# A change to a kernel

A Trainium2 kernel in raw Bass. Each change is traced through the code before it is run; then its result is given, and at the end why.

## The inputs

From the reference program:

~~~python
D_MODEL = 1024
BATCH = 1
SEQ = 512
DEPTH = 1
ATT_HEADS = 8
ATT_HEAD_DIM = 64
ATT_WIDTH = ATT_HEADS * ATT_HEAD_DIM
ROPE_FRACTION_DIV = 4
ATT_ROPE_DIM = ATT_HEAD_DIM // ROPE_FRACTION_DIV
ROPE_THETA = 500000.0
IDX_HEADS = 4
IDX_DIM = 64
IDX_ROPE_DIM = IDX_DIM // ROPE_FRACTION_DIV
TOPK_MAX = 256
Q_BLOCK = 128
RET_HEADS = 4
RET_QK_DIM = 64
RET_V_DIM = 128
RET_QK_WIDTH = RET_HEADS * RET_QK_DIM
RET_V_WIDTH = RET_HEADS * RET_V_DIM
RET_CHUNK = 128
RET_THETA = 10000.0
MIX_WIDTH = ATT_WIDTH + RET_V_WIDTH
SPLITS = (ATT_WIDTH, ATT_WIDTH, ATT_WIDTH, ATT_WIDTH,
          IDX_HEADS * IDX_DIM, IDX_DIM, IDX_HEADS,
          RET_QK_WIDTH, RET_QK_WIDTH, RET_V_WIDTH, RET_V_WIDTH)
IN_WIDTH = 4 * ATT_WIDTH + IDX_HEADS * IDX_DIM + IDX_DIM + IDX_HEADS + 2 * RET_QK_WIDTH + 2 * RET_V_WIDTH
EPS = 1e-6
kernel_name = "hymba_dsa_retention_gated_layer"
_drawn_inputs = setup_inputs
def setup_inputs(seed: int = 0) -> dict:
    key = jax.random.key(seed)
    kx, kg, kin, kout, kf = jax.random.split(key, 5)
    x = jax.random.normal(kx, (BATCH, SEQ, D_MODEL), jnp.float32)
    norm_gain = 1.0 + 0.02 * jax.random.normal(kg, (DEPTH, D_MODEL), jnp.float32)
    w_in = jax.random.normal(kin, (DEPTH, D_MODEL, IN_WIDTH), jnp.float32) * (D_MODEL ** -0.5)
    w_out = jax.random.normal(kout, (DEPTH, MIX_WIDTH, D_MODEL), jnp.float32) * (MIX_WIDTH ** -0.5)
    final_gain = 1.0 + 0.02 * jax.random.normal(kf, (D_MODEL,), jnp.float32)
    return {"x": x, "norm_gain": norm_gain, "w_in": w_in, "w_out": w_out, "final_gain": final_gain}
def setup_inputs(seed=0):
    import zlib
    import numpy as np
    out = dict(_drawn_inputs(seed))
    spreads = {}
    factors = {'norm_gain': 2.987, 'final_gain': 2.874}
    for name, (base, spread) in spreads.items():
        noise = np.random.default_rng([zlib.crc32(name.encode()), seed]).standard_normal(out[name].shape)
        drawn = base * np.exp(spread * noise) if base else spread * noise
        out[name] = __import__('jax').numpy.asarray(drawn.astype(out[name].dtype))
    for name, factor in factors.items():
        out[name] = (out[name] * factor).astype(out[name].dtype)
    return out
~~~

## The kernel

This version passes the check below. Parts that the changes do not touch are left out, as marked.

~~~python
from contextlib import ExitStack
import numpy as np
import concourse.bass as bass
from concourse import mybir
F32 = mybir.dt.float32
F32R = mybir.dt.float32r
ALU = mybir.AluOpType
ACT = mybir.ActivationFunctionType
P = 128
SEQ, D_MODEL = 512, 1024
MT = SEQ // P
KT = D_MODEL // P
HEADS, HD = 8, 64
ATT_W = HEADS * HD
# ... lines 15 to 18 left out
RH, RQK, RV = 4, 64, 128
# ... lines 20 to 23 left out
TAKEN = -3e38
NEVER = -2e38
IDX_W = IDX_HEADS * IDX_DIM + IDX_DIM + IDX_HEADS
BASE = 4 * ATT_W
CHUNKS = [("idx", BASE, IDX_W), ("q", 0, ATT_W), ("k", ATT_W, ATT_W), ("v", 2 * ATT_W, ATT_W),
# ... lines 29 to 32 left out
NCH = len(CHUNKS)
CW = 512
OUT_CH = D_MODEL // CW
# ... lines 36 to 40 left out
GROUPS = NCH * MT
OUT_PIECES = [(m, n * CW, CW) for n in range(OUT_CH) for m in range(MT)]
OUT_PIECES[-1:] = [(MT - 1, D_MODEL - CW + w, CW // 2) for w in (0, CW // 2)]
OUT_GROUPS = len(OUT_PIECES)
LEFT = 5 * P
# ... lines 46 to 52 stand in the diff
ROUNDS = TOPK // 8
WARM_UP = 9
BY_K = 2
TAB_WIDTHS = [("att_cos", MT * ROPE_HALF), ("att_sin", MT * 2 * ROPE_HALF),
              ("ret_cos", MT * RET_HALF), ("ret_sin", MT * 2 * RET_HALF), ("decay", RH * P),
              ("xi", 2 * P), ("zeta", RH), ("g_chunk", 2), ("causal", P)]
# ... lines 59 to 66 left out
def tables():
# ... lines 68 to 88 left out
    put("zeta", (np.exp(log_g[:, None] * (P - 1.0 - i)[None, :]) * RQK ** -0.5).T)
    put("g_chunk", np.repeat(np.exp(log_g * P).reshape(2, 2), RQK, axis=1).T)
    put("causal", np.where(i[None, :] <= i[:, None], 0.0, MASKED))
    return t
def first_chunk(x, norm_gain, w_in):
    x = x[0].reshape(SEQ, KT, P).transpose(2, 1, 0)
    w = w_in[0][:, BASE:BASE + IDX_W].reshape(KT, P, IDX_W).transpose(1, 0, 2)
    both = np.concatenate([x, w], axis=2).reshape(P, KT * FIRST_ROW)
    return np.concatenate([norm_gain[0].reshape(KT, P).T, both], axis=1)
def unit_source(u, w_in, w_out):
    c = u // QS
    if c < NCH:
        _, c0, w = CHUNKS[c]
        src = w_in[0]
    else:
        c0, w, src = CW * (c - NCH), CW, w_out[0]
    k0 = KQ * (u % QS)
    return src[k0 * P:(k0 + KQ) * P, c0:c0 + w].rearrange("(k p) c -> p k c", p=P), w
def splits_at(slot):
# ... lines 108 to 120 stand in the diff
        n = min(4 if g <= 9 else 3 if g <= 15 else 2, ROUNDS * (MT - 1) - done)
        done += n
    return range(done - n, done) if slot >= TOPK0 else range(0)
def transposed(g):
    c = g // MT
    if g < 0 or g >= GROUPS or c not in (0, 1, 2, C_RQK):
        return None
    return g if c < 3 else g - MT
def hymba_layer(nc, x, w_in, w_out, final_gain, table, first, out):
    with ExitStack() as ctx:
        def sb(name, shape, dt=F32):
            return ctx.enter_context(nc.sbuf_tensor(name, shape, dt))
        def sem(name):
            return ctx.enter_context(nc.semaphore(name))
        tab = sb("tab", [P, TAB_W])
        ident_t = sb("ident_t", [P, P])
        ident = ident_t[:, :]
        xT_hi = sb("xT_hi", [P, KT, SEQ], F32R)
        xT_lo = sb("xT_lo", [P, KT, SEQ], F32R)
        w_raw = sb("w_raw", [P, RAW, KQ * CW])
        w_hi = sb("w_hi", [P, RING, KQ * CW], F32R)
# ... lines 142 to 147 left out
        with nc.sbuf_tensor("idx_z", [P, MT, IDX_ROW], F32) as idx_z:
# ... lines 149 to 155 left out
        v_att = sb("v_att", [P, MT, ATT_W])
# ... lines 157 to 159 left out
        keys = [None] + [sb(f"keys{b}", [P, (b + 1) * P]) for b in range(1, MT)]
# ... lines 161 to 163 left out
        probs = [work[:, 0:2, :], prob_odd[:, :, :]]
        probT = work[:, 2:4, :]
# ... lines 166 to 172 left out
        x_rows = [v_ret[:, 0:2, :], v_ret[:, 2:4, :], v_att[:, 0:2, :], v_att[:, 2:4, :]]
        x_rows = [t.rearrange("p a c -> p (a c)") for t in x_rows]
        th = sb("th", [P, CW])
        tmp = sb("tmp", [P, CW])
        rope_a, rope_b = th, tmp
        st_sb = sb("st_sb", [P, RH * P])
        q_pad = sb("q_pad", [P, 2, 2, P])
        half_rstd_row = sb("half_rstd_row", [P, SEQ])
        state = zt[:, :, :].rearrange("p n (a e) -> p n a e", a=2)
# ... lines 182 to 191 stand in the diff
        x_again = retT[:, 0:4, :]
        fgain = retT[:, 4:6, :].rearrange("p a c -> p (a c)")
        bank = [ctx.enter_context(nc.psum_tensor(f"bank{i}", [P, 512], F32)) for i in range(8)]
        proj_ps, score_ps, trans_ps, att_ps, mid_ps = bank[0:2], bank[2:4], bank[4:6], bank[6], bank[7]
# ... lines 196 to 216 left out
        klo_done, q_hi_done, q_rest_done, q_lo_done, qk_done, max_done, negmax_done, exp_done = sems(
            "klo_done q_hi_done q_rest_done q_lo_done qk_done max_done negmax_done exp_done")
        rden_done, p_scaled = sems("rden_done p_scaled")
        pt_done, pt_evac, pv_done, y_stashed, att_mixed = sems(
# ... lines 221 to 230 left out
        def T(name):
            lo, hi = TAB[name]
            return tab[:, lo:hi]
# ... lines 234 to 258 left out
        block = ctx.enter_context(nc.Block())
        def cols(b):
            return (b + 1) * P
        @block.sync
        def _(sp):
# ... lines 264 to 291 left out
            sp.dma_start(x_again[:, 0, :], x[0, 0:P, 0:CW]).then_inc(again_in[0], 16)
            sp.dma_start(fgain, final_gain.rearrange("(a d) -> a d", a=1).broadcast_to([P, D_MODEL])).then_inc(fgain_in, 16)
            for i in range(1, OUT_CH * MT):
# ... lines 295 to 298 left out
                sp.dma_start(x_again[:, i % 4, :], x[0, m * P:(m + 1) * P, n * CW:(n + 1) * CW]).then_inc(again_in[i % 4], 16)
# ... lines 300 to 305 left out
        def _(pe):
# ... lines 307 to 309 left out
            def first_products(u, kk):
# ... lines 311 to 327 left out
                for m in range(MT):
                    mm = pe.matmul(z_bank(m)[:, 0:IDX_W], xT_hi[:, k, m * P:(m + 1) * P], split_unit(w_lo, u)[:, kk, :],
                                   start=False, stop=False)
                return mm
            def last_products(u, m):
                o, t = z_bank(m)[:, 0:IDX_W], slice(m * P, (m + 1) * P)
                for kk in range(KQ):
# ... lines 335 to 337 left out
                    mm = pe.matmul(o, xT_lo[:, k, t], split_unit(w_hi, u)[:, kk, :], start=False, stop=k == KT - 1)
                mm.then_inc(proj_done, 1)
            def proj(g, q):
# ... lines 341 to 346 left out
                if q == 0:
# ... lines 348 to 355 left out
                    elif g >= GROUPS + 2:
                        pe.wait_ge(h_added, g - 2 - GROUPS + 1)
# ... lines 358 to 364 left out
                for kk in range(KQ):
# ... lines 366 to 368 left out
                    if c == C_AG:
# ... lines 370 to 372 left out
                        mm = pe.matmul(o, hi[:, kk, e], xT_lo[:, k, :], start=False, stop=last)
# ... lines 374 to 376 left out
                    mm = pe.matmul(o, xl, hi[:, kk, c0:c0 + w], start=False, stop=last)
                if q == QS - 1:
                    mm.then_inc(proj_done, 1)
                elif m == MT - 1:
                    mm.then_inc(w_used, 1)
            def transpose_group(g):
# ... lines 383 to 392 left out
                for j in range(4):
                    mm = pe.transpose(mid_ps[:, j * P:(j + 1) * P], zt[:, g % 2, j * P:(j + 1) * P], ident)
                mm.then_inc(t_done, 1)
            def transpose_index(m):
# ... lines 397 to 401 left out
                for j in range(3):
                    mm = pe.transpose(idx_t_ps(m)[:, j * P:(j + 1) * P], idx_z[:, m, j * P:(j + 1) * P], ident)
                mm.then_inc(t_done, 1)
            def index_logits(b):
                if b == 1:
                    pe.wait_ge(idx_lo_done, MT)
                for h in range(IDX_HEADS):
# ... lines 409 to 413 left out
                    q, o = idx_q[:, h, b * P:(b + 1) * P], idx_ps[h][:, 0:cols(b)]
                    pe.matmul(o, q, idx_kh[:, 0:cols(b)], start=True, stop=False)
                    pe.matmul(o, q, idx_kl[:, 0:cols(b)], start=False, stop=True).then_inc(idx_mm, 1)
            def turn_rstd():
                pe.wait_ge(rstd_spread, 1)
                pe.wait_ge(t_evac, 3 * MT)
                pe.wait_ge(klo_done, MT)
# ... lines 421 to 462 stand in the diff
                pe.wait_ge(t_evac, 4 * MT)
                pe.wait_ge(q_padded, 2 * (n + 1))
                if n >= 1:
                    pe.wait_ge(y_ret_psum, n)
                for p in range(2):
                    mm = pe.matmul(mid_ps[:, 2 * p * P:2 * (p + 1) * P], krT[:, p, n * P:(n + 1) * P],
                                   q_pad[:, p, :, :], start=True, stop=True)
                mm.then_inc(st_mm, 1)
            def ret_kv(n):
                pe.wait_ge(st_evac, n + 1)
                pe.wait_ge(kz_done, n + 1)
                for h in range(RH):
                    r = 64 * (h % 2)
                    mm = pe.matmul(mid_ps[r:r + 64, (h // 2) * RV:(h // 2 + 1) * RV],
                                   kz[:, n, h * RQK:(h + 1) * RQK], v_ret[:, n, h * RV:(h + 1) * RV],
                                   start=True, stop=True)
                mm.then_inc(kv_mm, 1)
            def ret_out(n):
                pe.wait_ge(st_evac, n + 1)
                pe.wait_ge(state_step, RH * min(n + 1, MT - 1))
                for p in range(2):
# ... lines 484 to 486 left out
                    for h in (2 * p, 2 * p + 1):
                        mm = pe.matmul(mid_ps[:, h * RV:(h + 1) * RV], st_sb[:, h * P:(h + 1) * P],
                                       v_ret[:, n, h * RV:(h + 1) * RV], start=(n == 0), stop=(n == 0 or h % 2 == 1))
# ... lines 490 to 496 stand in the diff
                    e = ATT_W + j * P
                    mm = pe.transpose(trans_ps[1][:, j * P:(j + 1) * P], mix[:, m, e:e + P], ident)
                mm.then_inc(mixT_mm, 1)
# ... lines 500 to 506 left out
            for g in range(MT, GROUPS + OUT_GROUPS):
# ... lines 508 to 514 left out
                if 0 <= g - (GROUPS - 1) < MT:
                    transpose_mix(g - (GROUPS - 1))
                if g >= MT + 2:
                    transpose_group(g - 2)
                if g == ATT0 - 1:
                    turn_rstd()
                if MT + 2 <= g <= 2 * MT:
                    index_logits(g - MT - 1)
                proj(g, 2)
                proj(g, 3)
                if g == MT + 1:
# ... lines 526 to 539 stand in the diff
                        pe.wait_ge(qx_done, MT - 1)
                    ret_out(n)
        @block.scalar
        def _(act):
            def split_hi(u):
# ... lines 545 to 552 left out
                act.activation(split_unit(w_hi, u), raw_unit(u), ACT.Copy).then_inc(whi_done, 1)
            def x_hi(k):
                act.activation(xT_hi[:, k, :], xT_raw[k], ACT.Copy, scale=gain[:, k:k + 1]).then_inc(xhi_done, 1)
            def square_x(m):
# ... lines 557 to 559 left out
                act.activation(squares[0], x_rows[m], ACT.Square, scale=D_MODEL ** -0.5,
                               accum_out=ssq[:, m:m + 1]).then_inc(sq_act, 1)
            act.wait_ge(ident_done, 1)
            act.activation(half_rstd_row[:, 0:1], ident[:, 0:1], ACT.Exp).then_inc(warmed, 1)
            def first_hi(u, kk):
                act.activation(split_unit(w_hi, u)[:, kk, :], raw_unit(u)[:, kk, :], ACT.Copy).then_inc(whi_done if kk else whi_first[u], 1)
# ... lines 566 to 576 left out
            def project_out(g):
                c, m = g // MT, g % MT
                act.wait_ge(proj_done, g + 1)
                if c == 0:
                    k0, k1 = 4 * IDX_DIM, 5 * IDX_DIM
                    act.activation(idx_z[:, m, 0:k1], z_bank(g)[:, 0:k1], ACT.Copy)
                    act.activation(idx_z[:, m, k1:IDX_ROW], z_bank(g)[:, k0:IDX_W], ACT.Copy).then_inc(z_done, 1)
# ... lines 584 to 586 left out
                src = z_bank(g)
                scale = rstd[:, m:m + 1]
                i = transposed(g)
                if i is not None:
# ... lines 591 to 594 left out
                    act.activation(zt[:, g % 2, :], src[:, :], ACT.Copy, scale=scale).then_inc(z_done, 1)
                elif c in (C_V, C_RV):
                    dst = (v_att if c == C_V else v_ret)[:, m, :]
                    act.activation(dst, src[:, :], ACT.Copy, scale=scale).then_inc(z_done, 1)
                else:
# ... lines 600 to 609 left out
                    else:
                        act.activation(th[:, :], src[:, :], ACT.Tanh, scale=half_rstd[:, m:m + 1]).then_inc(tanh_done, 1)
            def transposed_out(g):
# ... lines 613 to 618 left out
                if c == 0:
# ... lines 620 to 623 left out
                    act.activation(idx_kh[:, t], ps[:, 2 * P:3 * P], ACT.Copy).then_inc(t_evac, 1)
# ... lines 625 to 633 left out
                src = mid_ps[:, :].rearrange("p (a t) -> p a t", a=4)
                dst = {1: qT, C_RQK: retT[:, 0:4, :]}[c][:, :, t]
                act.activation(dst, src, ACT.Copy).then_inc(t_evac, 1)
            def relus(b):
                for h in range(IDX_HEADS):
# ... lines 639 to 642 left out
                    act.activation(work[:, h, 0:cols(b)], idx_ps[h][:, 0:cols(b)], ACT.Relu).then_inc(relu_done, 1)
            def round_q(b, dst, r, hh):
                return act.activation(dst[r:r + 64, hh::2, :], qT[64 * hh:64 * hh + 64, :, b * P:(b + 1) * P], ACT.Copy)
            def block_q_hi(b):
                if b:
                    act.wait_ge(qk_done, HEADS * b)
                round_q(b, q_hl, 0, 0)
                round_q(b, q_lh, 64, 1).then_inc(q_hi_done, 1)
# ... lines 651 to 685 stand in the diff
                    if h == 0 and n:
                        act.wait_ge(ret_step, 3 * n)
                        act.wait_ge(ret_sq, RH * n)
                    act.activation(st_sb[:, h * RV:(h + 1) * RV], mid_ps[:, h * RV:(h + 1) * RV], ACT.Square, scale=RV ** -0.5,
                                   accum_out=ret_ms[:, h:h + 1]).then_inc(ret_sq, 1)
            def att_hi(m):
                t = slice(m * P, (m + 1) * P)
                act.wait_ge(proj_done, GROUPS - MT + m + 1)
                act.wait_ge(att_mixed, m + 1)
                act.activation(xT_hi[:, 0:KH, t], attT[:, :, t], ACT.Copy).then_inc(att_hi_done, 1)
            def ret_hi(m):
                act.wait_ge(proj_done, GROUPS - MT + m + 1)
                act.wait_ge(mixT_mm, m + 1)
                act.activation(xT_hi[:, KH:KT, m * P:(m + 1) * P], trans_ps[1][:, :].rearrange("p (k t) -> p k t", k=KH),
                               ACT.Copy).then_inc(ret_hi_done, 1)
            def rstd_row():
                act.wait_ge(rstd_turned, 1)
                act.activation(half_rstd_row[:, :], mid_ps[:, :], ACT.Copy).then_inc(rstd_row_done, 1)
# ... lines 704 to 714 left out
            for g in range(MT, GROUPS + OUT_GROUPS):
                if 0 <= g - (GROUPS - 2) < MT - 1:
                    att_hi(g - (GROUPS - 2))
                if 0 <= g - (GROUPS - 1) < MT:
                    ret_hi(g - (GROUPS - 1))
# ... lines 720 to 728 left out
                if g == ATT0 - 1:
                    rstd_row()
                if g < GROUPS:
                    project_out(g)
                if g == MT + 1:
                    transposed_out(2)
                    transposed_out(3)
# ... lines 736 to 754 stand in the diff
                    i = g - GROUPS
                    act.wait_ge(h_added, i + 1)
                    if i:
# ... lines 758 to 762 left out
                    tile, c0 = c0 // CW * MT + m, c0 % CW
                    if i < OUT_GROUPS - 1:
                        act.activation(st_sb[:, 0:w], x_again[:, tile % 4, c0:c0 + w], ACT.Square,
                                       scale=D_MODEL ** -0.5, accum_out=out_ms[:, i:i + 1]).then_inc(h_sq, 1)
                    if complete:
# ... lines 768 to 770 left out
                        act.activation(right, right, ACT.Copy, scale=out_rstd[:, m:m + 1]).then_inc(right_ready, 1)
                        act.wait_ge(right_ready, m + 1)
                        act.dma_start(out[0, m * P:(m + 1) * P, LEFT:D_MODEL], right).then_inc(right_stored, 16)
        @block.gpsimd
        def _(pool):
            step = 0
            def xi_times_q(m):
                t = slice(m * P, (m + 1) * P)
                pool.wait_ge(t_evac, 3 * MT + m + 1)
                pool.tensor_tensor(qxT[:, :, t], qrT[:, :, t], T("xi").rearrange("p (a t) -> p a t", a=2),
                                   ALU.mult).then_inc(qx_done, 1)
# ... lines 782 to 786 left out
            def rsqrt(out, ms, eps_at, done, count, more=None):
                n = ms.shape[1]
                if more is None:
                    pool.tensor_scalar(eps_at, ms, EPS, None, ALU.add).then_inc(done, 1)
                else:
                    pool.tensor_scalar(eps_at, ms, more, EPS, ALU.add, ALU.add).then_inc(done, 1)
                pool.wait_ge(done, count + 1)
                pool.tensor_tensor(out, eps_at, minus_half[:, 0:n], ALU.pow).then_inc(done, 1)
                pool.wait_ge(done, count + 2)
            pool.memset(ident, 0.0).then_inc(ident_zero, 1)
# ... lines 797 to 802 left out
            def x_rstd(pair):
# ... lines 804 to 807 left out
                pool.tensor_scalar(half_rstd[:, c], rstd[:, c], 0.5, None, ALU.mult).then_inc(hrstd_done, 1)
# ... lines 809 to 812 left out
            for x in range(2):
                here, there = rope_halves(x)
                chain(pool.tensor_tensor(ta[:, :, :, here], z[:, :, :, here], cos, ALU.mult))
                last = chain(pool.tensor_tensor(tb[:, :, :, here], z[:, :, :, there], sin[:, :, :, here], ALU.mult))
            pool.wait_ge(rope_step, last)
            pool.tensor_tensor(z[:, :, :, 0:2 * ROPE_HALF], ta, tb, ALU.add).then_inc(rope_done, MT)
            x_rstd(1)
            for g in range(MT, GROUPS):
# ... lines 821 to 845 left out
                for s in range(2):
# ... lines 847 to 849 left out
                    last = chain(pool.tensor_tensor(tb[:, :, s, :], z[:, :, 1 - s, :],
                                                    sin[:, :, s, :].broadcast_to([P, heads, half]), ALU.mult))
                pool.wait_ge(rope_step, last)
                add = pool.tensor_tensor(z, ta, tb, ALU.add)
                add.then_inc(rope_done, 1)
                if c in (1, 2):
                    continue
                if m < MT - 1:
                    pool.wait_ge(rope_done, i + 1)
                    pool.tensor_tensor(kz[:, m, :].rearrange("p (h d) -> p h d", h=RH), z4[:, RH:2 * RH, :],
                                       T("zeta").rearrange("p (h d) -> p h d", d=1).broadcast_to([P, RH, RQK]),
                                       ALU.mult).then_inc(kz_done, 1)
# ... lines 862 to 879 left out
            for n in range(MT):
# ... lines 881 to 886 left out
                pool.tensor_scalar(rcoef, ret_r, half_rstd[:, n:n + 1], None, ALU.mult).then_inc(ret_step, 1)
                pool.wait_ge(ret_step, 3 * n + 3)
            for m in range(MT):
# ... lines 890 to 894 left out
                pool.tensor_scalar(out_ms1[:, m:m + 1], left, right, EPS, ALU.add, ALU.add).then_inc(h_part, 1)
# ... lines 896 to 899 left out
        def _(dve):
# ... lines 901 to 910 left out
            def square_x(m):
                dve.wait_ge(rows_in[m], 16)
                dve.tensor_tensor_reduce(out=squares[1], in0=x_rows[m], in1=x_rows[m], scale=1.0 / D_MODEL,
                                         scalar=0.0, op0=ALU.mult, op1=ALU.add, accum_out=ssq[:, m:m + 1]).then_inc(sq_dve, 1)
            def scale_z(m):
                dve.wait_ge(z_done, m + 1)
                dve.wait_ge(hrstd_done, m // 2 + 1)
                dve.tensor_scalar(idx_z[:, m, :], idx_z[:, m, :], rstd[:, m:m + 1], None, ALU.mult).then_inc(z_scaled, 1)
# ... lines 919 to 944 left out
            for x in range(2):
                here, there = rope_halves(x)
                dve.tensor_tensor(ta[:, :, :, here], z[:, :, :, here], cos, ALU.mult).then_inc(rope_dve_step, 1)
                dve.tensor_tensor(tb[:, :, :, here], z[:, :, :, there], sin[:, :, :, here], ALU.mult).then_inc(rope_dve_step, 1)
            dve.wait_ge(rope_dve_step, 4)
            dve.tensor_tensor(z[:, :, :, 0:2 * ROPE_HALF], ta, tb, ALU.add).then_inc(rope_dve_done, 1)
# ... lines 951 to 976 left out
            def index_scores(b):
                dve.wait_ge(z_scaled, b + 1)
                for h in range(IDX_HEADS):
                    dve.wait_ge(relu_done, IDX_HEADS * (b - 1) + h + 1)
                    src, w = work[:, h, 0:cols(b)], w_idx[:, b, h:h + 1]
                    if h == 0:
                        ins = dve.tensor_scalar(keys[b][:, :], src, w, None, ALU.mult)
                    else:
                        dve.wait_ge(score_step, 5 * (b - 1) + h)
                        ins = dve.scalar_tensor_tensor(out=keys[b][:, :], in0=src, scalar=w, in1=keys[b][:, :],
                                                       op0=ALU.mult, op1=ALU.add)
# ... lines 988 to 990 left out
                diag = keys[b][:, b * P:(b + 1) * P]
                dve.tensor_tensor(diag, diag, T("causal"), ALU.add).then_inc(score_step, 1)
            def topk_round(r):
# ... lines 994 to 996 left out
                dve.max(top8[:, :], keys[b][:, :]).then_inc(round_step, 1)
                dve.wait_ge(round_step, 2 * r + 1)
                dve.match_replace(keys[b][:, :], top8[:, :], keys[b][:, :], TAKEN).then_inc(round_step, 1)
# ... lines 1000 to 1024 stand in the diff
                dve.wait_ge(proj_done, g + 1)
                dve.wait_ge(rstd_row_done, 1)
                dve.tensor_tensor(attT[:, n, :], proj_ps[g % 2][:, :], half_rstd_row[:, :], ALU.mult).then_inc(az_done, 1)
            def att_gate(n):
                dve.wait_ge(tanh_done, n + 1)
                dve.scalar_tensor_tensor(out=attT[:, n, :], in0=th[:, :], scalar=1.0, in1=attT[:, n, :], op0=ALU.add,
                                         op1=ALU.mult).then_inc(agate_done, 1)
            def ret_gate(m):
# ... lines 1033 to 1037 left out
                dve.scalar_tensor_tensor(out=half if straight else tmp[:, :], in0=th[:, :], scalar=1.0,
                                         in1=proj_ps[(MT * C_RG + m) % 2][:, :], op0=ALU.add,
                                         op1=ALU.mult).then_inc(rgate_done, 1)
                if not straight:
                    dve.wait_ge(rgate_done, m + 1)
# ... lines 1043 to 1054 stand in the diff
                t = slice(b * P, (b + 1) * P)
                if b < STASHED:
# ... lines 1057 to 1063 stand in the diff
                dve.wait_ge(st_mm, n + 1)
                if n:
                    dve.wait_ge(ret_mm, n)
                dve.tensor_tensor(st_sb[:, :], mid_ps[:, :], T("decay"), ALU.mult).then_inc(st_evac, 1)
            def next_state(n):
# ... lines 1069 to 1075 left out
                for h in range(RH):
                    p, hh = h // 2, h % 2
                    r, w = slice(64 * hh, 64 * hh + 64), slice(hh * RV, (hh + 1) * RV)
# ... lines 1079 to 1081 left out
                    else:
                        ins = dve.scalar_tensor_tensor(out=state[r, n % 2, p, w], in0=state[r, (n - 1) % 2, p, w],
                                                       scalar=T("g_chunk")[r, p:p + 1], in1=kv,
                                                       op0=ALU.mult, op1=ALU.add)
                    ins.then_inc(state_step, 1)
            def retention_out(n):
# ... lines 1088 to 1090 left out
                if n < MT - 1:
                    dve.tensor_tensor(half.rearrange("p (h d) -> p h d", h=RH), y, co, ALU.mult).then_inc(y_ret_psum, 1)
                    return
                dve.wait_ge(*tmp_last_read[0])
                dve.tensor_tensor(tmp[:, :].rearrange("p (h d) -> p h d", h=RH), y, co, ALU.mult).then_inc(y_ret_psum, 1)
                dve.wait_ge(y_ret_psum, n + 1)
                dve.wait_ge(rgate_done, n + 1)
                dve.tensor_tensor(half, half, tmp[:, :], ALU.mult).then_inc(ret_mixed, 1)
            def att_lo(m):
                t = slice(m * P, (m + 1) * P)
# ... lines 1101 to 1103 left out
            def ret_lo(m):
                t = slice(m * P, (m + 1) * P)
                dve.wait_ge(ret_hi_done, m + 1)
                dve.tensor_tensor(xT_lo[:, KH:KT, t], trans_ps[1][:, :].rearrange("p (k t) -> p k t", k=KH),
                                  xT_hi[:, KH:KT, t].bitcast(F32), ALU.subtract).then_inc(ret_lo_done, 1)
            def add_residual(i):
                m, c0, width = OUT_PIECES[i]
                w, tile, c0 = slice(c0, c0 + width), c0 // CW * MT + m, c0 % CW
                h = x_again[:, tile % 4, c0:c0 + width]
                dve.wait_ge(proj_done, GROUPS + i + 1)
                dve.wait_ge(again_in[tile % 4], 16 * (tile // 4 + 1))
                dve.tensor_tensor(h, proj_ps[i % 2][:, 0:width], h, ALU.add).then_inc(h_added, 1)
# ... lines 1116 to 1122 stand in the diff
                                             scalar=out_ms1[:, m:m + 1], op0=ALU.mult, op1=ALU.add,
                                             accum_out=out_ms[:, i:i + 1]).then_inc(h_sq_last, 1)
                dve.tensor_tensor(h_out[:, m, w], h, fgain[:, w], ALU.mult).then_inc(h_gained, 1)
            def normalise(m, i):
                dve.wait_ge(h_gained, i + 1)
                dve.wait_ge(h_step, 2 * m + 2)
                w = slice(0, LEFT)
                dve.tensor_scalar(h_out[:, m, w], h_out[:, m, w], out_rstd[:, m:m + 1], None, ALU.mult).then_inc(left_ready, 1)
            for g in range(MT, GROUPS + OUT_GROUPS):
                if 0 <= g - (GROUPS - 2) < MT - 1:
                    att_lo(g - (GROUPS - 2))
                if 0 <= g - (GROUPS - 1) < MT:
                    ret_lo(g - (GROUPS - 1))
# ... lines 1136 to 1144 left out
                if g >= GROUPS:
                    add_residual(g - GROUPS)
                    m, c0, w = OUT_PIECES[g - GROUPS]
                    if c0 + w == D_MODEL:
                        normalise(m, g - GROUPS)
                if MT + 2 <= g <= 2 * MT:
# ... lines 1151 to 1158 stand in the diff
                    ret_gate(g - MT * C_RG)
                if RET0 <= g < RET0 + 2 * MT and (g - RET0) % 2 == 0:
                    decayed((g - RET0) // 2)
                if block_split_at(g) is not None:
# ... lines 1163 to 1173 stand in the diff
                    att_lo(MT - 1)
                for r in rounds_at(g):
                    topk_round(r)
# ... lines 1177 to 1191 left out
~~~

## The check

Each version is built for the chip and then run in the instruction-level simulator with its race detector on. The run must end, and the outputs must be finite and agree with the reference within bounds. A version can fail by a data race, a semaphore race, a deadlock, NaN or inf, wrong values, a read of memory that it has not written, or a refusal by the build. The simulator fills memory that was never written with NaN and refuses most reads of bytes that still belong to an earlier tile.

## Change 1, to the kernel above

~~~diff
--- before.py
+++ after.py
@@ -46,7 +46,12 @@
 C_V, C_RQK, C_RV, C_AG, C_RG = 3, 4, 5, 6, 7
 ATT0 = MT * C_RQK
 PAIRS = HEADS // 2
-STEPS = MT * PAIRS
+VISITS = [(b, (2 * i, 2 * i + 1), ATT0 + PAIRS * b + 2 * i + 1) for b in range(2) for i in range(PAIRS // 2)]
+VISITS += [(b, (p,), ATT0 + PAIRS * b + p) for b in range(2, MT) for p in range(PAIRS)]
+NV = len(VISITS)
+VISIT_AT = {slot: v for v, (_, _, slot) in enumerate(VISITS)}
+HEADS_TO = [sum(2 * len(pairs) for _, pairs, _ in VISITS[:v]) for v in range(NV + 1)]
+VISITS_TO = [sum(block < b for block, _, _ in VISITS) for b in range(MT + 1)]
 RET0 = MT * C_AG
 STASHED = 2
 TOPK0 = 6
@@ -108,13 +113,16 @@
     u = QS * (slot // MT + 1)
     units = {0: [u], 1: [u + 1], 3: [u + 2, u + 3]}
     return [x for x in units.get(slot % MT, []) if x < UNITS]
-def steps_before_mix(m):
-    return min(STEPS, GROUPS - 2 + m - ATT0)
+def visits_before_mix(m):
+    return sum(slot + 1 < GROUPS - 1 + m for _, _, slot in VISITS)
 def block_split_at(slot):
     if slot == ATT0 - 3:
         return 0
-    s = slot + 1 - ATT0
-    return s // PAIRS if 0 < s < STEPS and s % PAIRS == 0 else None
+    v = VISIT_AT.get(slot)
+    return VISITS[v][0] + 1 if v is not None and v + 1 < NV and VISITS[v + 1][0] != VISITS[v][0] else None
+def visit_heads(v):
+    b, pairs, _ = VISITS[v]
+    return [(2 * p + hh, hh, slice(i * CW // 2, i * CW // 2 + (b + 1) * P)) for i, p in enumerate(pairs) for hh in range(2)]
 def rounds_at(slot):
     done = 0
     for g in range(TOPK0, slot + 1):
@@ -182,10 +190,10 @@
         small = sb("small", [P, 104])
         squares = [half.rearrange("p a c -> p (a c)") for half in (work[:, 0:2, :], work[:, 2:4, :])]
         ssq, rstd, half_rstd = small[:, 8:12], small[:, 12:16], small[:, 16:20]
-        row_max = small[:, 20:22]
-        neg_max = small[:, 22:24]
+        row_max = small[:, 0:4]
+        neg_max = small[:, 4:8]
         den = small[:, 24:40].rearrange("p (b h) -> p b h", b=2)
-        rden = small[:, 40:44].rearrange("p (s h) -> p s h", s=2)
+        rden = small[:, 40:48].rearrange("p (s h) -> p s h", s=2)
         ret_ms, ret_r, rcoef = small[:, 56:60], small[:, 60:64], small[:, 64:68]
         out_ms, out_ms1, out_rstd = small[:, 92:92 + OUT_GROUPS], small[:, 76:80], small[:, 80:84]
         minus_half, ms_eps = small[:, 84:88], small[:, 88:92]
@@ -421,42 +429,46 @@
                 for m in range(MT):
                     mm = pe.transpose(mid_ps[:, m * P:(m + 1) * P], half_rstd_row[:, m * P:(m + 1) * P], ident)
                 mm.then_inc(rstd_turned, 1)
-            def values(s):
-                b, p = s // PAIRS, s % PAIRS
-                if p == 0 and 1 <= b <= STASHED:
+            def values(v):
+                b, pairs, _ = VISITS[v]
+                if v == VISITS_TO[b] and 1 <= b <= STASHED:
                     pe.wait_ge(y_stashed, b)
-                elif p == 0 and b > STASHED:
+                elif v == VISITS_TO[b] and b > STASHED:
                     pe.wait_ge(att_mixed, b)
-                pe.wait_ge(pt_evac, 2 * s + 2)
-                for j in range(b + 1):
-                    for hh in range(2):
-                        h = 2 * p + hh
-                        mm = pe.matmul(att_ps[64 * hh:64 * hh + 64, p * P:(p + 1) * P], v_att[:, j, h * HD:(h + 1) * HD],
-                                       probT[:, hh, j * P:(j + 1) * P], start=(j == 0), stop=(j == b))
+                pe.wait_ge(pt_evac, 2 * v + 2)
+                for i, p in enumerate(pairs):
+                    for j in range(b + 1):
+                        k = slice(i * CW // 2 + j * P, i * CW // 2 + (j + 1) * P)
+                        for hh in range(2):
+                            h = 2 * p + hh
+                            mm = pe.matmul(att_ps[64 * hh:64 * hh + 64, p * P:(p + 1) * P], v_att[:, j, h * HD:(h + 1) * HD],
+                                           probT[:, hh, k], start=(j == 0), stop=(j == b))
                 mm.then_inc(pv_done, 1)
-            def transpose_probs(s):
-                b = s // PAIRS
+            def transpose_probs(v):
+                b, pairs, _ = VISITS[v]
                 for hh in range(2):
-                    pe.wait_ge(p_scaled, 2 * s + hh + 1)
-                    if s >= 1:
-                        pe.wait_ge(pt_evac, 2 * s + hh - 1)
+                    pe.wait_ge(p_scaled, HEADS_TO[v + 1] - 1 + hh)
+                    if v >= 1:
+                        pe.wait_ge(pt_evac, 2 * v + hh - 1)
                     for m in range(MT):
-                        if hh and s == steps_before_mix(m):
+                        if hh and v == visits_before_mix(m):
                             pe.wait_ge(ret_lo_done, m + 1)
-                    for j in range(b + 1):
-                        mm = pe.transpose(trans_ps[hh][:, j * P:(j + 1) * P], probs[s % 2][:, hh, j * P:(j + 1) * P], ident)
+                    for i in range(len(pairs)):
+                        for j in range(b + 1):
+                            k = slice(i * CW // 2 + j * P, i * CW // 2 + (j + 1) * P)
+                            mm = pe.transpose(trans_ps[hh][:, k], probs[v % 2][:, hh, k], ident)
                     mm.then_inc(pt_done, 1)
-            def scores(s):
-                b, p = s // PAIRS, s % PAIRS
+            def scores(v):
+                b = VISITS[v][0]
                 pe.wait_ge(klo_done, MT)
                 pe.wait_ge(q_lo_done, b + 1)
                 pe.wait_ge(q_rest_done, b + 1)
-                for hh in range(2):
-                    if s == 0:
+                for i, (h, hh, k) in enumerate(visit_heads(v)):
+                    if v == 0:
                         pe.wait_ge(relu_done, IDX_HEADS * (MT - 1))
-                    else:
-                        pe.wait_ge(max_done, 2 * s + hh - 1)
-                    h, o = 2 * p + hh, score_ps[hh][:, 0:cols(b)]
+                    elif i < 2:
+                        pe.wait_ge(max_done, HEADS_TO[v] - 1 + hh)
+                    o = score_ps[hh][:, k]
                     pe.matmul(o, q_hl[:, h, :], k_stack[:, h, 0:cols(b)], start=True, stop=False)
                     pe.matmul(o, q_lh[:, h, :], k_stack[:, h, 0:cols(b)], start=False, stop=True).then_inc(qk_done, 1)
             def ret_scores(n):
@@ -490,7 +502,7 @@
                 mm.then_inc(ret_mm, 1)
             def transpose_mix(m):
                 pe.wait_ge(ret_mixed, m + 1)
-                pe.wait_ge(pt_evac, 2 * steps_before_mix(m))
+                pe.wait_ge(pt_evac, 2 * visits_before_mix(m))
                 if m >= 1:
                     pe.wait_ge(ret_lo_done, m)
                 for j in range(KH):
@@ -526,14 +538,14 @@
                     transpose_index(2)
                     transpose_index(3)
                 retention = RET0 <= g < RET0 + 2 * MT
-                if 0 <= g - ATT0 < STEPS:
-                    scores(g - ATT0)
-                if 0 <= g - ATT0 - 2 < STEPS:
-                    values(g - ATT0 - 2)
+                if g in VISIT_AT:
+                    scores(VISIT_AT[g])
+                if g - 2 in VISIT_AT:
+                    values(VISIT_AT[g - 2])
                 if retention and (g - RET0) % 2 == 0:
                     ret_scores((g - RET0) // 2)
-                if 0 <= g - ATT0 - 1 < STEPS:
-                    transpose_probs(g - ATT0 - 1)
+                if g - 1 in VISIT_AT:
+                    transpose_probs(VISIT_AT[g - 1])
                 if retention and (g - RET0) % 2:
                     n = (g - RET0) // 2
                     if n == 1:
@@ -651,35 +663,39 @@
             def block_q_rest(b):
                 round_q(b, q_hl, 0, 1)
                 round_q(b, q_lh, 64, 0).then_inc(q_rest_done, 1)
-            def exps(s):
-                b, p = s // PAIRS, s % PAIRS
-                act.wait_ge(negmax_done, s + 1)
-                if p == 0 and b >= 2:
-                    act.wait_ge(rden_done, PAIRS * (b - 1))
-                for hh in range(2):
-                    pr = probs[s % 2][:, hh, 0:cols(b)]
-                    act.activation(pr, pr, ACT.Exp, bias=neg_max[:, hh:hh + 1], scale=HD ** -0.5,
-                                   accum_out=den[:, b % 2, 2 * p + hh:2 * p + hh + 1]).then_inc(exp_done, 1)
-            def scale_probs(s):
-                b = s // PAIRS
-                act.wait_ge(rden_done, s + 1)
-                for hh in range(2):
-                    pr = probs[s % 2][:, hh, 0:cols(b)]
-                    act.activation(pr, pr, ACT.Copy, scale=rden[:, s % 2, hh:hh + 1]).then_inc(p_scaled, 1)
+            def exps(v):
+                b = VISITS[v][0]
+                act.wait_ge(negmax_done, v + 1)
+                if v == VISITS_TO[b] and b >= 2:
+                    act.wait_ge(rden_done, VISITS_TO[b - 1])
+                for i, (h, hh, k) in enumerate(visit_heads(v)):
+                    pr = probs[v % 2][:, hh, k]
+                    act.activation(pr, pr, ACT.Exp, bias=neg_max[:, i:i + 1], scale=HD ** -0.5,
+                                   accum_out=den[:, b % 2, h:h + 1]).then_inc(exp_done, 1)
+            def scale_probs(v):
+                act.wait_ge(rden_done, v + 1)
+                for i, (h, hh, k) in enumerate(visit_heads(v)):
+                    pr = probs[v % 2][:, hh, k]
+                    act.activation(pr, pr, ACT.Copy, scale=rden[:, v % 2, i:i + 1]).then_inc(p_scaled, 1)
             def stash_y(b):
-                act.wait_ge(pv_done, PAIRS * (b + 1))
+                act.wait_ge(pv_done, VISITS_TO[b + 1])
                 act.wait_ge(q_lo_done, b + 1)
                 act.activation(qT[:, :, b * P:(b + 1) * P], att_ps[:, :].rearrange("p (a t) -> p a t", a=PAIRS),
                                ACT.Copy).then_inc(y_stashed, 1)
-            def probT_out(s):
-                b = s // PAIRS
+            def probT_out(v):
+                b, pairs, _ = VISITS[v]
                 for hh in range(2):
-                    act.wait_ge(pt_done, 2 * s + hh + 1)
-                    if s >= 1:
-                        act.wait_ge(pv_done, s)
+                    act.wait_ge(pt_done, 2 * v + hh + 1)
+                    if v >= 1:
+                        act.wait_ge(pv_done, v)
                     elif hh == 0:
                         act.wait_ge(score_step, 5 * (MT - 1))
-                    act.activation(probT[:, hh, 0:cols(b)], trans_ps[hh][:, 0:cols(b)], ACT.Copy).then_inc(pt_evac, 1)
+                    if len(pairs) == 1:
+                        dst, src = probT[:, hh, 0:cols(b)], trans_ps[hh][:, 0:cols(b)]
+                    else:
+                        dst, src = (t.rearrange("p (i c) -> p i c", i=2)[:, :, 0:cols(b)]
+                                    for t in (probT[:, hh, :], trans_ps[hh][:, :]))
+                    act.activation(dst, src, ACT.Copy).then_inc(pt_evac, 1)
             def ret_squares(n):
                 act.wait_ge(ret_mm, n + 1)
                 for h in range(RH):
@@ -736,19 +752,19 @@
                 next_block = block_split_at(g)
                 if next_block is not None:
                     block_q_hi(next_block)
-                if 0 <= g - ATT0 < STEPS:
-                    exps(g - ATT0)
+                if g in VISIT_AT:
+                    exps(VISIT_AT[g])
                 if next_block is not None:
                     block_q_rest(next_block)
-                if 0 <= g - ATT0 - 1 < STEPS:
-                    probT_out(g - ATT0 - 1)
+                if g - 1 in VISIT_AT:
+                    probT_out(VISIT_AT[g - 1])
                 if RET0 <= g < RET0 + 2 * MT and (g - RET0) % 2 == 1:
                     ret_squares((g - RET0) // 2)
-                done = g - ATT0 - 2
-                if 0 <= done < PAIRS * STASHED and done % PAIRS == PAIRS - 1:
-                    stash_y(done // PAIRS)
-                if 0 <= g - ATT0 < STEPS:
-                    scale_probs(g - ATT0)
+                for b in range(STASHED):
+                    if VISIT_AT.get(g - 2) == VISITS_TO[b + 1] - 1:
+                        stash_y(b)
+                if g in VISIT_AT:
+                    scale_probs(VISIT_AT[g])
                 if g - (GROUPS - 2) == MT - 1:
                     att_hi(MT - 1)
                 if g >= GROUPS:
@@ -1000,25 +1016,22 @@
                 if r % ROUNDS == ROUNDS - 1:
                     dve.wait_ge(round_step, 2 * r + 2)
                     dve.tensor_scalar(keys[b][:, :], keys[b][:, :], NEVER, MASKED, ALU.is_gt, ALU.mult).then_inc(mask_done, 1)
-            def masked_max(s):
-                b = s // PAIRS
+            def masked_max(v):
+                b = VISITS[v][0]
                 dve.wait_ge(mask_done, b) if b else None
-                if s:
-                    dve.wait_ge(negmax_done, s)
-                    dve.wait_ge(exp_done, 2 * s)
-                prob = probs[s % 2]
-                for hh in range(2):
-                    dve.wait_ge(qk_done, 2 * s + hh + 1)
-                    if s >= 2:
-                        dve.wait_ge(pt_done, 2 * s + hh - 3)
-                    if b == 0:
-                        mask, o = T("causal"), prob[:, hh, 0:P]
-                    else:
-                        mask, o = keys[b][:, :], prob[:, hh, 0:cols(b)]
-                    dve.tensor_tensor_reduce(out=o, in0=score_ps[hh][:, 0:cols(b)], in1=mask, scale=1.0, scalar=TAKEN,
-                                             op0=ALU.add, op1=ALU.max, accum_out=row_max[:, hh:hh + 1]).then_inc(max_done, 1)
-                dve.wait_ge(max_done, 2 * s + 2)
-                dve.tensor_scalar(neg_max, row_max, -(HD ** -0.5), None, ALU.mult).then_inc(negmax_done, 1)
+                if v:
+                    dve.wait_ge(negmax_done, v)
+                    dve.wait_ge(exp_done, HEADS_TO[v])
+                if v >= 2:
+                    dve.wait_ge(pt_done, 2 * (v - 1))
+                for i, (h, hh, k) in enumerate(visit_heads(v)):
+                    dve.wait_ge(qk_done, HEADS_TO[v] + i + 1)
+                    mask = keys[b][:, :] if b else T("causal")
+                    dve.tensor_tensor_reduce(out=probs[v % 2][:, hh, k], in0=score_ps[hh][:, k], in1=mask, scale=1.0, scalar=TAKEN,
+                                             op0=ALU.add, op1=ALU.max, accum_out=row_max[:, i:i + 1]).then_inc(max_done, 1)
+                n = HEADS_TO[v + 1] - HEADS_TO[v]
+                dve.wait_ge(max_done, HEADS_TO[v + 1])
+                dve.tensor_scalar(neg_max[:, 0:n], row_max[:, 0:n], -(HD ** -0.5), None, ALU.mult).then_inc(negmax_done, 1)
             tmp_last_read = [None]
             def att_z(n):
                 g = MT * C_AG + n
@@ -1043,12 +1056,13 @@
                     dve.wait_ge(y_ret_psum, m + 1)
                     dve.tensor_tensor(half, half, tmp[:, :], ALU.mult).then_inc(ret_mixed, 1)
                     tmp_last_read[0] = (ret_mixed, m + 1)
-            def reciprocal(s):
-                b, p = s // PAIRS, s % PAIRS
-                dve.wait_ge(exp_done, 2 * s + 2)
-                if s >= 2:
-                    dve.wait_ge(p_scaled, 2 * (s - 1))
-                dve.reciprocal(rden[:, s % 2, :], den[:, b % 2, 2 * p:2 * p + 2]).then_inc(rden_done, 1)
+            def reciprocal(v):
+                b, pairs, _ = VISITS[v]
+                n, h = 2 * len(pairs), 2 * pairs[0]
+                dve.wait_ge(exp_done, HEADS_TO[v + 1])
+                if v >= 2:
+                    dve.wait_ge(p_scaled, HEADS_TO[v - 1])
+                dve.reciprocal(rden[:, v % 2, 0:n], den[:, b % 2, h:h + n]).then_inc(rden_done, 1)
             def attention_out(b):
                 if b == 0:
                     dve.wait_ge(agate_done, MT)
@@ -1057,7 +1071,7 @@
                     dve.wait_ge(y_stashed, b + 1)
                     y = qT[:, :, t]
                 else:
-                    dve.wait_ge(pv_done, PAIRS * (b + 1))
+                    dve.wait_ge(pv_done, VISITS_TO[b + 1])
                     y = att_ps[:, :].rearrange("p (a t) -> p a t", a=PAIRS)
                 dve.tensor_tensor(attT[:, :, t], y, attT[:, :, t], ALU.mult).then_inc(att_mixed, 1)
             def decayed(n):
@@ -1116,7 +1130,7 @@
                 dve.wait_ge(h_added, i + 1)
                 dve.wait_ge(fgain_in, 16)
                 if i == 0:
-                    dve.wait_ge(qk_done, 2 * STEPS)
+                    dve.wait_ge(qk_done, MT * HEADS)
                 if i == OUT_GROUPS - 1:
                     dve.wait_ge(h_part, 1)
                     dve.tensor_tensor_reduce(out=tmp[:, 0:width], in0=h, in1=h, scale=1.0 / D_MODEL,
@@ -1151,8 +1165,8 @@
                     index_scores(g - MT - 1)
                 if MT * C_AG <= g < MT * C_RG:
                     att_z(g - MT * C_AG)
-                if 0 <= g - ATT0 < STEPS:
-                    masked_max(g - ATT0)
+                if g in VISIT_AT:
+                    masked_max(VISIT_AT[g])
                 if MT * C_AG <= g < MT * C_RG:
                     att_gate(g - MT * C_AG)
                 if MT * C_RG <= g < GROUPS:
@@ -1163,11 +1177,11 @@
                     block_q_lo(block_split_at(g))
                 if MT * C_RG <= g < MT * C_RG + STASHED:
                     attention_out(g - MT * C_RG)
-                s = g - ATT0 - 2
-                if PAIRS * STASHED <= s < STEPS and s % PAIRS == PAIRS - 1:
-                    attention_out(s // PAIRS)
-                if 0 <= g - ATT0 < STEPS:
-                    reciprocal(g - ATT0)
+                for b in range(STASHED, MT):
+                    if VISIT_AT.get(g - 2) == VISITS_TO[b + 1] - 1:
+                        attention_out(b)
+                if g in VISIT_AT:
+                    reciprocal(VISIT_AT[g])
                 if RET0 <= g < RET0 + 2 * MT and (g - RET0) % 2 == 1:
                     retention_out((g - RET0) // 2)
                 if g - (GROUPS - 2) == MT - 1:
~~~

### Trace

1. The diff, in order.
- Constants: `VISITS`, `NV`, `VISIT_AT`, `HEADS_TO`, `VISITS_TO` replace `STEPS`.
- `visits_before_mix`, `block_split_at`, `visit_heads`: slot arithmetic and column slices.
- `small`: `row_max` to columns 0:4, `neg_max` to 4:8, `rden` widened to 40:48.
- PE: `values`, `transpose_probs`, `scores` on `att_ps`, `trans_ps`, `score_ps`, `probT`; semaphores pt_evac, p_scaled, pt_done, max_done, qk_done, pv_done. `transpose_mix` count and PE slot tests.
- ACT: `exps`, `scale_probs`, `stash_y`, `probT_out` and slot tests.
- DVE: `masked_max`, `reciprocal`, `attention_out`, `add_residual` counts and slot tests.

2. The constants by hand. ATT0 = 16, PAIRS = 4, RET0 = 24, GROUPS = 32. Blocks 0 and 1 give visits at slots 17, 19, 21, 23, each with two pairs. Blocks 2 and 3 give slots 24 to 31, one pair each. NV = 12. `HEADS_TO` = 0, 4, 8, 12, 16, 18, ..., 32. `VISITS_TO` = 0, 2, 4, 8, 12. `visits_before_mix` gives 10, 11, 12, 12. `block_split_at` gives 0 at slot 13 and 1, 2, 3 at 19, 23, 27, the slots that the removed formula also gave.

3. Does every head get covered once, in fitting columns? `visit_heads(0)` is (0,0,0:128), (1,1,0:128), (2,0,256:384), (3,1,256:384). For visit 2 the slices are 0:256 and 256:512. Visit 8 uses 0:512. All fit in a 512-column bank, and index i is head `2*pairs[0]+i`, so `den[:, b % 2, h:h + n]` matches `rden[:, v % 2, 0:n]`.

4. `small` columns. The printed views leave 0:8 and 44:48 free. Could `top8`, `gain` or `w_idx` lie there? Their definitions are left out, so this stays undecided and carries no weight.

5. `scores` between visits. For `v` = 1 the wait is `max_done` 3 for bank `score_ps[0]` and 4 for `score_ps[1]`. In visit 0 the last read of `score_ps[0]` is i = 2, third increment; of `score_ps[1]` it is i = 3, fourth. Both banks are free when the new visit writes. For visit 5, counts 17 and 18 likewise name the two heads of visit 4. The handoff between visits closes on `elif i < 2: pe.wait_ge(max_done, HEADS_TO[v] - 1 + hh)`.

6. `scores` inside a two-pair visit. Does anything hold the i = 2 matmul back while the DVE reads the same bank? Visit 0 at slot 17:
- PE i = 0 writes `score_ps[0][:, 0:128]`; `.then_inc(qk_done, 1)` makes it 1.
- PE i = 1 writes `score_ps[1]`, qk_done 2.
- PE i = 2 writes `score_ps[0][:, 256:384]`. At v = 0 the only wait is relu_done 12, already met for i = 0. At v ≥ 1 the branch `elif i < 2` gives i = 2 no wait at all.
- DVE i = 0 runs `dve.wait_ge(qk_done, HEADS_TO[v] + i + 1)`, threshold 1, then reads `score_ps[0][:, 0:128]` on all 128 partitions.
The read may begin as soon as i = 0 completes, and PE never waits on its max_done before i = 2. Nothing orders the DVE read of bank 2 against the PE write of bank 2. The same holds for i = 1 against i = 3 on bank 3, and for visits 1, 2 and 3.

7. Do the disjoint columns save it? The bytes 0:128 and 256:384 differ. The Trainium skill's PSUM page says that a TensorE write and a VectorE read on one bank and 32-partition quadrant at once raise `PSUM_COLLISION`, disjoint columns included, and that its rule is to guard by bank and quadrant rather than address. Here all four quadrants are shared. The removed code had one head per bank per step: its next write to that bank waited on `max_done` 2s+hh-1, so the pairing was ordered. The new form loses it inside a visit.

8. Is the overlap real in time? After i = 0, PE has the two matmuls of i = 1 and then those of i = 2, with no wait between. The DVE read of 128 fp32 elements costs roughly (120+128)/0.96, about 258 ns, after its wait. PE can be writing i = 2 within that time. Even where mask or exp waits delay DVE, only chance separates the two; for i = 1 and later reads PE is still issuing too.

9. Does `start=True` at i = 2 damage i = 0? It clears written-bits of the bank, not data, and the i = 0 group is finished. The values stay right.

10. `masked_max` reuse. v = 4 waits negmax_done 4, exp_done 16, pt_done 6: transposes of visits 0 to 2 are finished, so `probs[0]` is free. `row_max` and `neg_max` rewrites are covered by those waits. Closed.

11. `exps` and `reciprocal`. Block 2 waits rden_done 2, block 0's two reciprocals; block 3 waits 4. `reciprocal(2)` waits p_scaled 4, visit 0's four scalings. Closed.

12. `transpose_probs`. For v = 0, hh = 0 waits p_scaled 3, which covers i = 0 and i = 2; hh = 1 waits 4. Each bank gets one pt_done after all its transposes, so ACT reads `trans_ps[hh]` only when the bank is complete, unlike step 6. Rewrites wait pt_evac 2v+hh-1. The strided copy moves columns 0:128 and 256:384 for block 0, exactly the written ones.

13. Can the new slots deadlock? PE: visit 0 scored at 17, transposed at 18, `values` at 19; visit 3 at 23, 24, 25; visit 4 at 24, 25, 26. At 25 PE runs `values(3)` before `transpose_probs(4)`, so ACT's `pv_done` 4 for `probT_out(4)` arrives. `stash_y(0)` comes at 21 with pv_done 2, and `values(2)` waits y_stashed 1 at 23. `stash_y(1)` at 25 precedes `values(4)` at 26. `attention_out(2)` at 29 precedes `values(8)` at 30. No cycle appears in the printed waits.

14. Last counts. `qk_done` ends at 32 = `MT * HEADS`; block_q_hi(1) waits 8 at slot 19, after `scores(1)`. `ret_lo_done` waits occur at v = 10 and 11, matching `transpose_mix(0)` and `(1)`. Closed.

15. Weighing. Handoffs, counts and values close, apart from the undisclosed `small` columns. The first fault met is at slot 17: PE's i = 2 write into `score_ps[0]` is unordered with the DVE's i = 0 read of the same bank, and it repeats in all four double visits. The forecast is a PSUM bank conflict, reported as a data race.

Verdict before the run: it fails with a data race (chance of passing: 12 in 100).

### Result

The version failed with a data race.

~~~text
PsumBankConflict: PSUM bank conflict (core 0): DVE READ(bank2) and the earlier PE WRITE(bank2) both use PSUM bank 2, partitions 0-31, and nothing orders them: the earlier instruction is PE instruction #519 and engine DVE is only synchronized with PE instructions through #515.
Prior Instruction I-821 :  PE Matmult out=[dt.float32@bank2_set+256:[[512, 128], [1, 128]]] in=[dt.float32r@k_stack_set+1024:[[4096, 128], [1, 128]], dt.float32r@q_lh_set+256:[[1024, 128], [1, 128]]] start_tensor_calc=False stop_tensor_calc=True tile_size=(128, 128) tile_position=(0, 0)  update:S[qk_done]++1
Current Instruction I-3132 : DVE TENSOR_TENSOR_REDUCE_ADD_MAX wait:S[qk_done]>=1 out=[dt.float32@work_set:[[2048, 128], [1, 128]], dt.float32@small_set:[[104, 128], [1, 1]]] in=[dt.float32@bank2_set:[[512, 128], [1, 128]], dt.float32@tab_set+1254:[[1382, 128], [1, 128]], -300000000000000000000000000000000000000, 1] isa_opcode=174 verify=True op_name=TENSOR_TENSOR_REDUCE_ADD_MAX rd1_en=True subdim=0 shape=CustomDveShape.TTSS imm2=0.0 row=2 perf_max=0 stateful=False 
~~~

## Trying a fix

Step 6 found this fault: PE instruction #519 writes `bank2_set+256`, head i = 2's columns, while the DVE read of bank 2 waits for `qk_done` >= 1, synchronizing with PE only through #515. Each read must wait for its bank's last `qk_done` of the visit.

~~~diff
--- before.py
+++ after.py
@@ -1026,5 +1026,5 @@
                     dve.wait_ge(pt_done, 2 * (v - 1))
                 for i, (h, hh, k) in enumerate(visit_heads(v)):
-                    dve.wait_ge(qk_done, HEADS_TO[v] + i + 1)
+                    dve.wait_ge(qk_done, HEADS_TO[v + 1] - 1 + hh)
                     mask = keys[b][:, :] if b else T("causal")
                     dve.tensor_tensor_reduce(out=probs[v % 2][:, hh, k], in0=score_ps[hh][:, k], in1=mask, scale=1.0, scalar=TAKEN,
~~~

In visit 0 the reads of bank 2 wait for count 3 and those of bank 3 for count 4, after the last write to each bank. Single-pair visits keep their old thresholds, and the existing `max_done` waits guard the next visit. PE needs no read of the same visit to finish its scores, so no waiting cycle arises. The remaining risk is a second fault hidden behind this one, chiefly a left-out use of `small` columns 0:8 or 44:48. Chance of passing: 87 in 100.

The patched version passed the check.

The pass confirms the new counts: no bank conflict and no deadlock. It was not run on a chip. The patch cures the fault. In a double visit the first read no longer runs beside the matmuls of the second and third heads, and the second read no longer runs beside those of the third and fourth. "Each read must wait" is too strong: PE `max_done` waits before those heads would also order the bank. The left-out `small` columns were not tested alone.

## Why change 1 failed

The deciding rule is from the Trainium skill's PSUM page: two engines on one bank and quadrant must be kept apart, even at disjoint columns. Before the change each step put one head in each bank, so the wait for that head's `qk_done` was also the wait for the bank's last write, and `max_done` held back the next one.

By that page, if the accesses overlap on a chip, `PSUM_COLLISION` is raised and the read can return wrong data. This was not run on a chip.

The trace in hindsight. The forecast was right. Step 6 decided it, and step 7 supplied the rule that disjoint columns do not help. Step 4 rested on left-out lines; the patched version leaves the `small` columns as the change set them, so its pass suggests that they are free. The handoffs between visits in step 5 and the slot order in step 13 were not contradicted: the patched version keeps both and ended without deadlock. The possible overlap time in step 8 is an estimate, not run. Its last words, that PE is still issuing for "i = 1 and later reads", are too wide: the changed code's reads of i = 2 and i = 3 already waited for the third and fourth `qk_done` of the visit, each the last write to its bank in that visit.

To carry over. When a change puts several matmul outputs in one PSUM bank, check that waits order each read by another engine against every write to the same bank and quadrant, either after the write or before it, even where the columns are disjoint.
